# A change to a kernel

A Trainium2 kernel in Tile for eight cores. Each change is traced through the code before it is run; then its result is given, and at the end why.

## The inputs

From the reference program:

~~~python
D_MODEL = 1024
BATCH = 1
SEQ = 512
DEPTH = 1
HEAD_DIM = 64
A_HEADS = 8
DIL_PATTERNS = ((128, 1), (512, 4), (2048, 16))
DIL_BLOCK = 128
B_HEADS = 8
B_KV_HEADS = 2
B_GROUP = B_HEADS // B_KV_HEADS
CMP_LEN = 32
CMP_STRIDE = 16
CMP_HIDDEN = 128
SEL_BLOCK = 64
SEL_TOPN = 16
SEL_Q_CHUNK = 64
CMP_OVERLAP = (1.0, 2.0, 2.0, 2.0, 1.0)
WIN_LEN = 512
WIN_BLOCK = 128
N_BRANCH = 3
REL_BUCKETS = 32
REL_MAX_DIST = 2048
N_HEADS_TOTAL = A_HEADS + B_HEADS
FFN_HIDDEN = ((-(-8 * D_MODEL // 3)) + 255) // 256 * 256
RMS_EPS = 1e-6
A_WIDTH = A_HEADS * HEAD_DIM
B_WIDTH = B_HEADS * HEAD_DIM
KV_WIDTH = B_KV_HEADS * HEAD_DIM
GATE_WIDTH = B_HEADS * N_BRANCH
IN_SPLITS = (A_WIDTH, A_WIDTH, A_WIDTH, B_WIDTH, KV_WIDTH, KV_WIDTH, KV_WIDTH, KV_WIDTH, KV_WIDTH, KV_WIDTH, GATE_WIDTH)
IN_WIDTH = sum(IN_SPLITS)
SCALE = HEAD_DIM ** -0.5
kernel_name = "hybrid_dilated_nsa_layer"
_drawn_inputs = setup_float32
def setup_float32(seed: int = 0) -> dict:
    key = jax.random.key(0)
    ks = jax.random.split(key, 18)
    f32 = jnp.float32
    nrm = lambda k, shape, scale: jax.random.normal(k, shape, f32) * scale
    return {
        "x": nrm(ks[0], (BATCH, SEQ, D_MODEL), 1.0),
        "norm1_g": 1.0 + nrm(ks[1], (DEPTH, D_MODEL), 0.02),
        "w_in": nrm(ks[2], (DEPTH, D_MODEL, IN_WIDTH), D_MODEL ** -0.5),
        "rel_bias": nrm(ks[3], (REL_BUCKETS, N_HEADS_TOTAL), 0.1),
        "cmp_pos": nrm(ks[4], (DEPTH, CMP_LEN, HEAD_DIM), 0.2),
        "cmp_k_w1": nrm(ks[5], (DEPTH, CMP_LEN, HEAD_DIM, CMP_HIDDEN), (CMP_LEN * HEAD_DIM) ** -0.5),
        "cmp_k_b1": nrm(ks[6], (DEPTH, CMP_HIDDEN), 0.02),
        "cmp_k_w2": nrm(ks[7], (DEPTH, CMP_HIDDEN, HEAD_DIM), CMP_HIDDEN ** -0.5),
        "cmp_v_w1": nrm(ks[8], (DEPTH, CMP_LEN, HEAD_DIM, CMP_HIDDEN), (CMP_LEN * HEAD_DIM) ** -0.5),
        "cmp_v_b1": nrm(ks[9], (DEPTH, CMP_HIDDEN), 0.02),
        "cmp_v_w2": nrm(ks[10], (DEPTH, CMP_HIDDEN, HEAD_DIM), CMP_HIDDEN ** -0.5),
        "w_out": nrm(ks[11], (DEPTH, A_WIDTH + B_WIDTH, D_MODEL), (A_WIDTH + B_WIDTH) ** -0.5),
        "norm2_g": 1.0 + nrm(ks[12], (DEPTH, D_MODEL), 0.02),
        "w_gate": nrm(ks[13], (DEPTH, D_MODEL, FFN_HIDDEN), D_MODEL ** -0.5),
        "w_up": nrm(ks[14], (DEPTH, D_MODEL, FFN_HIDDEN), D_MODEL ** -0.5),
        "w_down": nrm(ks[15], (DEPTH, FFN_HIDDEN, D_MODEL), FFN_HIDDEN ** -0.5),
        "norm_f_g": 1.0 + nrm(ks[16], (D_MODEL,), 0.02),
    }
def setup_float32(seed=0):
    import zlib
    import numpy as np
    out = dict(_drawn_inputs(seed))
    spreads = {}
    factors = {'norm1_g': 8.0,
     'rel_bias': 4.379,
     'cmp_k_b1': 8.0,
     'cmp_v_b1': 46.999,
     'norm2_g': 3.979,
     'norm_f_g': 8.154}
    for name, (base, spread) in spreads.items():
        noise = np.random.default_rng([zlib.crc32(name.encode()), seed]).standard_normal(out[name].shape)
        drawn = base * np.exp(spread * noise) if base else spread * noise
        out[name] = jnp.asarray(drawn.astype(out[name].dtype))
    for name, factor in factors.items():
        out[name] = (out[name] * factor).astype(out[name].dtype)
    return out
def setup_inputs():
    return {k: jnp.asarray(v).astype(jnp.bfloat16) for k, v in setup_float32(0).items()}
~~~

## The kernel

This version passes the check below. Parts that the changes do not touch are left out, as marked.

~~~python
import contextlib
import math
import numpy as np
import ml_dtypes
import concourse.bass as bass
from concourse import mybir
BF = mybir.dt.bfloat16
F32 = mybir.dt.float32
FH = mybir.dt.float16
AF = mybir.ActivationFunctionType
ALU = mybir.AluOpType
AX = mybir.AxisListType
# ... lines 13 to 15 left out
def input_shard_spec():
    return {
# ... lines 18 to 22 left out
        "w_down": (None, ALL, None),
# ... lines 24 to 33 left out
def _consts():
    bf = ml_dtypes.bfloat16
    ident = np.eye(128, dtype=np.float32)
# ... lines 37 to 44 left out
    lnc = np.log(np.maximum(mu, 1)).astype(np.float16)
    perm = np.zeros((128, 128), np.float32)
    perm[np.arange(128), (np.arange(128) % 32) * 4 + np.arange(128) // 32] = 1.0
    cb = np.concatenate([ident, perm], axis=1).astype(bf)
# ... lines 49 to 54 left out
    cf = np.concatenate([mk, pm, pm4], axis=1).astype(np.float32)
# ... lines 56 to 61 left out
    return cb, cf, hot, lnc, sel.reshape(2, 96, 768)
def kernel(tc, ins, outs):
# ... lines 64 to 70 left out
    x = ins["x"][0]
    w_in = ins["w_in"][0].rearrange("(k p) n -> p k n", p=128)
    with tc.sbuf_pool(name="sb", bufs=1) as sb, tc.psum_pool(name="ps", bufs=8) as pp:
        mall = [sb.tile([128, 8, 32], BF, name=f"mall{h}") for h in range(2)]
        hall = [sb.tile([128, 8, 256], BF, name=f"hall{h}") for h in range(2)]
        rcv = [[sb.tile([128, 8, 128], BF, name=f"rcv{h}{b}") for b in range(2)] for h in range(2)]
# ... lines 77 to 80 left out
        bufs = [t[:] for t in (*mall, *hall, *rcv[0], *rcv[1], *yall, hids, *rall, *kvall)]
        with tc.collective(replica_groups=GROUPS, shared_outs=bufs, sems=18) as cc:
            _body(tc, nc, ins, outs, sb, pp, cc, mall, hall, rcv, yall, hids, rall, cbd, cfd, hotd, lncd, seld, kvall, x, w_in)
def _body(tc, nc, ins, outs, sb, pp, cc, mall, hall, rcv, yall, hids, rall, cbd, cfd, hotd, lncd, seld, kvall, x, w_in):
    def bank(name):
        return pp.tile([128, 512], F32, name=name, tag="b")
    def bankb(name):
        return pp.tile([128, 1024], BF, name=name, tag="b")
    def exchange(i, out, in_, **kw):
        n = cc.remote_dma_broadcast_einops(out[:], in_, remote_sem=cc.sems[i], **kw)
        cc.wait_inc(cc.sems[i], n, acquire=[out[:]])
    dma = nc.sync.dma_start
    V, A, G, T = nc.vector, nc.scalar, nc.gpsimd, nc.tensor
# ... lines 94 to 97 left out
    cf = sb.tile([128, 380], F32, name="cf")
    hot = sb.tile([34, 640], BF, name="hot")
    lnc = sb.tile([128, 512], FH, name="lnc")
# ... lines 101 to 104 left out
    ident, perm = cb[:, 0:128], cb[:, 128:256]
    for i in range(4):
        dma(out=xs[:, i, :], in_=x[128 * i:128 * i + 128, :])
    A.dma_start(out=cb[:], in_=cbd[:])
# ... lines 109 to 111 left out
    G.memset(qtr[:], 0.25)
    A.dma_start(out=graw[0:8, :], in_=ins["norm1_g"][0].rearrange("(k p) -> k p", p=128))
    gpid = nc.gpsimd.partition_id()
    G.dma_start(out=tab[0:32, :].unsqueeze(2), in_=ins["rel_bias"].rearrange("b (a h) -> b a h", a=2)[:, :, bass.ds(gpid, 1)])
    G.dma_start(out=hot[:], in_=hotd[:])
    eps = sb.tile([128, 1], F32, name="eps")
    rc3 = sb.tile([128, 4, 3], F32, name="rc3")
    hpart = sb.tile([128, 64], F32, name="hpart")
    G.memset(eps[:], 1e-6)
    G.memset(rc3[:], 1.0)
    G.memset(hpart[:], 0.0)
    for a, nm in enumerate(("k", "v")):
        G.dma_start(out=posn[:, 64 * a:64 * a + 64], in_=ins["cmp_pos"][0])
    G.dma_start(out=graw2[:], in_=ins["norm2_g"][0].rearrange("(k p) -> k p", p=128))
    for a, nm in enumerate(("k", "v")):
        G.dma_start(out=b1r[64 * a:64 * a + 1, :], in_=ins[f"cmp_{nm}_b1"][0:1])
        G.dma_start(out=w2[:, a, :], in_=ins[f"cmp_{nm}_w2"][0])
    G.memset(tab[32:34, :], 1.0)
    G.memset(tab[32:34, 1:2], 0.0)
    G.memset(tab[32:33, 1:2], 1.0)
    pid = nc.sync.partition_id()
    grp = pid // 4
    gq = gpid % 4
    wgt, wgs = {}, {}
    for nm, n in (("A", 128), ("B", 64), ("G", 3), ("V", 64), ("C", 96)):
# ... lines 137 to 139 left out
    def load_w(nm, c0, off, n=64):
        dma(out=wgt[nm][:, :, c0:c0 + n], in_=w_in[:, :, bass.ds(off, n)])
    load_w("C", 0, 2048 + pid * 96, 96)
    load_w("A", 0, pid * 64)
    load_w("A", 64, 512 + pid * 64)
    wm = sb.tile([128, 512], BF, name="wm")
    V.memset(wm[:], 1.0)
    dummy = sb.tile([128, 4], F32, name="dummy")
    onesf = sb.tile([128, 128], F32, name="onesf")
    G.memset(onesf[:], 1.0)
    A.activation(dummy[:, 2:3], wm[:, 0:1], AF.Abs_reciprocal_sqrt)
    warm = bank("warm")
    for _ in range(6):
        T.matmul(warm[:], lhsT=wm[:, 0:128], rhs=wm[:], start=True, stop=True)
    qa = sb.tile([64, 512], FH, name="qa")
    ka = sb.tile([64, 512], FH, name="ka")
    qs = sb.tile([64, 512], FH, name="qs")
    qw = sb.tile([128, 512], FH, name="qw")
    k2 = sb.tile([128, 512], FH, name="k2")
    va = sb.tile([128, 4, 3, 64], BF, name="va")
    g12 = sb.tile([128, 16], F32, name="g12")
    xT = sb.tile([128, 8, 512], BF, name="xT")
    ss = sb.tile([128, 4], F32, name="ss")
    diag = sb.tile([128, 4, 128], FH, name="diag")
    junk2 = sb.tile([128, 128], BF, name="junk2")
# ... lines 165 to 171 stand in the diff
        c = slice(128 * i, 128 * i + 128)
        for k in range(8):
            T.matmul(gr[:, 0:128], lhsT=xT[:, k, c], rhs=xT[:, k, c], start=(k == 0), stop=(k == 7))
    def gram_post(i):
        V.tensor_tensor_reduce(out=junk2[:], in0=grs[i][:, 0:128], in1=ident, scale=1.0, scalar=0.0, op0=ALU.mult, op1=ALU.add, accum_out=ss[:, i:i + 1])
        A.activation(rc3[:, i, 0:1], ss[:, i:i + 1], AF.Abs_reciprocal_sqrt, scale=1.0 / 1024, bias=eps[:])
        A.activation(diag[:, i, :], ident, AF.Copy, scale=rc3[:, i, 0:1])
# ... lines 179 to 181 left out
    def spread(h):
        rp = bank("rp")
        for i in range(2):
            T.matmul(rp[:, 128 * i:128 * i + 128], lhsT=wm[:, 0:128], rhs=diag[:, 2 * h + i, :], start=True, stop=True)
        A.copy(out=rb[:, 256 * h:256 * h + 256], in_=rp[:, 0:256])
    def scale_w(eng, nm, c0=0, c1=None):
        c1 = c1 or wgt[nm].shape[2]
        n = c1 - c0
        eng.tensor_tensor(out=wgs[nm][:, :, c0:c1], in0=wgt[nm][:, :, c0:c1], in1=g12[:, 0:8].unsqueeze(2).to_broadcast([128, 8, n]), op=ALU.mult)
    def spin(n):
        sp = bank("spin")
        for _ in range(n):
            T.matmul(sp[:, 0:256], lhsT=wm[:, 0:128], rhs=wm[:, 0:256], start=True, stop=True)
    def x_turn(i):
        for b in range(2):
            pt = bankb("pt")
            for kk in range(4):
                k = 4 * b + kk
                T.transpose(pt[:, kk * 128:kk * 128 + 128], xs[:, i, k * 128:k * 128 + 128], ident)
            dst = xT[:, 4 * b:4 * b + 4, 128 * i:128 * i + 128]
            src = pt[:, 0:512].rearrange("p (k t) -> p k t", k=4)
            if i < 3 and b == 0:
                A.copy(out=dst, in_=src)
            else:
                V.tensor_copy(out=dst, in_=src)
    bps = []
    def bias_mm():
        bps.append(bank("fp"))
        bps.append(bank("fq"))
        T.matmul(bps[0][0:2, 0:320], lhsT=tab[:, :], rhs=hot[:, 0:320], start=True, stop=True)
        T.matmul(bps[1][0:2, 0:320], lhsT=tab[:, :], rhs=hot[:, 320:640], start=True, stop=True)
    def bias_copy():
# ... lines 214 to 228 stand in the diff
    kvm = sb.tile([96, 2, 256], FH, name="kvm")
    kvev = {}
    def kv_own(h):
        kp = bank("kp")
        for k in range(8):
            T.matmul(kp[0:96, 0:256], lhsT=wC[:, k, :], rhs=xT[:, k, 256 * h:256 * h + 256], start=(k == 0), stop=(k == 7))
        kvev[h] = V.tensor_tensor(out=kvm[:, h, :], in0=kp[0:96, 0:256], in1=rb[0:96, 256 * h:256 * h + 256], op=ALU.mult)
        exchange(14 + h, kvall[h][0:96], kvm[:, h, :], repeat="R p f -> S p R f")
    x_turn(0)
    x_turn(1)
    gp = bankb("gp")
    T.transpose(gp[:, 0:8], graw[0:8, :], ident[0:8, 0:8])
    V.tensor_copy(out=g12[:, 0:8], in_=gp[:, 0:8])
# ... lines 242 to 253 left out
    scale_w(G, "A", 64, 128)
    scale_w(G, "B")
# ... lines 256 to 258 left out
    A.activation(dummy[:, 3:4], rc3[:, 3, 0:1], AF.Exp)
    load_w("V", 0, 1024 + pid * 64)
    w1 = sb.tile([128, 8, 128], BF, name="w1")
    for a, nm in enumerate(("k", "v")):
        dma(out=w1[64 * a:64 * a + 64], in_=ins[f"cmp_{nm}_w1"][0].rearrange("l d h -> d l h"))
    dma(out=cf[:, 124:380], in_=cfd[:, 124:380])
    scale_w(G, "V")
    def after(dep, why, *insts):
        for ins in insts:
            tc.add_manual_dep(ins.ins, dep.ins.name, mybir.DependencyInfo(mybir.DependencyClass.Sync, mybir.DependencyReason.DATA), reason=why)
    for a in range(2):
        src = fs[a:a + 1, :]
        st = dma(out=strips[:, a, :], in_=bass.AP(tensor=src.tensor, offset=src.offset + 127, ap=[list(src.ap[0]), [-1, 128], [1, 512]]))
        after(kvev[1], "the strips queue behind the exchange of keys and values", st)
    dma(out=lnc[:], in_=lncd[:])
    load_w("G", 0, 2816 + pid * 3, 3)
    dma(out=cf[:, 0:124], in_=cfd[:, 0:124])
    xr = sb.tile([128, 2, 256], BF, name="xr")
# ... lines 277 to 283 stand in the diff
    gf = sb.tile([128, 256], BF, name="gf")
    R_OFF = (0, 128, 384, 768)
    lg = {u: sb.tile([128, 1280], F32, name="lg" + u) for u in "asw"}
    nm4 = {u: sb.tile([128, 4], F32, name="nm" + u) for u in "asw"}
    den = {u: sb.tile([128, 4], F32, name="den" + u) for u in "asw"}
    P = {u: sb.tile([128, 1280], BF, name="P" + u) for u in "asw"}
    PT = {u: sb.tile([128, 1280], BF, name="PT" + u) for u in "asw"}
    dg = {u: sb.tile([128, 4, 128], FH, name="dg" + u) for u in "asw"}
    gate = sb.tile([128, 4, 3], F32, name="gate")
    GB = {"a": strips[:, 0, :], "s": strips[:, 1, :], "w": strips[:, 1, :]}
    QK = {"a": (qa[:], ka[:]), "s": (qs[:], k2[0:64]), "w": (qw[64:128], k2[64:128])}
    sbk = {}
    def scores(us, *tiles):
        bs = [bank("s" + u) for u in us]
        o = 0
        for i in tiles:
            n = 128 * (i + 1)
            for u, b in zip(us, bs):
                q, k = QK[u]
                T.matmul(b[:, o:o + n], lhsT=q[:, i * 128:i * 128 + 128], rhs=k[:, 0:n], start=True, stop=u != "a")
                if u == "a":
                    T.matmul(b[:, o:o + n], lhsT=ident, rhs=lnc[:, 384 - 128 * i:512], start=False, stop=True)
                sbk[u, i] = b[:, o:o + n]
            o += n
    def soft_v(u, i):
        n = 128 * (i + 1)
        r = R_OFF[i]
        V.tensor_tensor_reduce(out=lg[u][:, r:r + n], in0=sbk[u, i], in1=GB[u][:, 384 - 128 * i:512],
                               scale=-1.0, scalar=3.0e38, op0=ALU.add, op1=ALU.min, accum_out=nm4[u][:, i:i + 1])
    def soft_a(u, i):
        n = 128 * (i + 1)
        r = R_OFF[i]
        A.activation(P[u][:, r:r + n], lg[u][:, r:r + n], AF.Exp, scale=-1.0, bias=nm4[u][:, i:i + 1], accum_out=den[u][:, i:i + 1])
    def soft(us, i):
        for u in us:
            soft_v(u, i)
            soft_a(u, i)
    def recip(u, h):
        hs = slice(2 * h, 2 * h + 2)
        V.reciprocal(den[u][:, hs], den[u][:, hs])
    def scl(u, i, eng=None):
        c = "asw".index(u)
        eng = eng or V
        if u == "a":
            eng.tensor_scalar(out=dg[u][:, i, :], in0=ident, scalar1=den[u][:, i:i + 1], scalar2=None, op0=ALU.mult)
        else:
            eng.tensor_scalar(out=dg[u][:, i, :], in0=ident, scalar1=den[u][:, i:i + 1], scalar2=gate[:, i, c:c + 1], op0=ALU.mult, op1=ALU.mult)
    def norm(u, h):
        recip(u, h)
        scl(u, 2 * h)
        scl(u, 2 * h + 1)
    tbk = {}
    def turn(u, h):
        for js in ((0, 1),) if h == 0 else ((0, 1), (2, 3)):
            b = bank("t" + u)
            o = 0
            for j in js:
                for i in range(max(j, 2 * h), 2 * h + 2):
                    r = R_OFF[i] + 128 * j
                    T.matmul(b[:, o:o + 128], lhsT=P[u][:, r:r + 128], rhs=dg[u][:, i, :], start=True, stop=True)
                    o += 128
            tbk[u, h, js[0]] = b[:, 0:o]
    def turned(u, h, j0, act=True):
        src = tbk[u, h, j0]
        p0 = P_OFF[h, j0]
        dst = PT[u][:, p0:p0 + src.shape[1]]
        if act:
            A.copy(out=dst, in_=src)
        else:
            V.tensor_copy(out=dst, in_=src)
    kcv = sb.tile([128, 528], FH, name="kcv")
    kq = sb.tile([128, 8, 31], FH, name="kq")
    post = sb.tile([128, 8], FH, name="post")
    gt = sb.tile([128, 2, 31], F32, name="gt")
    ge = sb.tile([128, 2, 31], FH, name="ge")
    hsum = sb.tile([128, 2, 32], F32, name="hsum")
    pct = sb.tile([31, 512], BF, name="pct")
# ... lines 361 to 363 left out
    cs = sb.tile([128, 4, 31], F32, name="cs")
    cmx = sb.tile([128, 4], F32, name="cmx")
    cden = sb.tile([128, 4], F32, name="cden")
    pc = sb.tile([128, 4, 31], F32, name="pc")
    pg = sb.tile([128, 4, 31], F32, name="pg")
    pcn = sb.tile([128, 4, 31], BF, name="pcn")
    pvb = [None, None]
    mts = [None, None]
    def take(ua, ub, h):
        ps = bank("take")
        for i in range(2):
            for a, u in enumerate((ua, ub)):
                T.matmul(ps[64 * a:64 * a + 64, 0:256], lhsT=sel[:, u, i, :], rhs=kvall[h][0:96, R_KV[u] + i, :],
                         start=(i == 0), stop=(i == 1), tile_position=(0, 64 * a))
        return ps[:, 0:256]
    def v_side(j):
        o = 192 * (j % 2)
        for k in range(8):
            T.matmul(pvb[j // 2][:, o:o + 64], lhsT=xT[:, k, j * 128:j * 128 + 128], rhs=wV[:, k, :], start=(k == 0), stop=(k == 7))
        for a, u in enumerate((3, 5)):
            for i in range(2):
                T.matmul(pvb[j // 2][:, o + 64 + 64 * a:o + 128 + 64 * a], lhsT=kvall[j // 2][0:96, R_KV[u] + i, (j % 2) * 128:(j % 2) * 128 + 128], rhs=sel[:, u, i, :],
                         start=(i == 0), stop=(i == 1))
    def v_evac(h):
# ... lines 388 to 398 stand in the diff
        def one(u, j, first, last):
            o = max(128 * j - 256 * h, 0)
            p0 = P_OFF[h, j]
            half = 0 if u == "a" else 64
            T.matmul(mt[half:half + 64, o:256], lhsT=va[:, j, "asw".index(u), :], rhs=PT[u][:, p0:p0 + 256 - o],
                     start=first, stop=last, tile_position=(0, half))
        for j in range(nj):
            one("a", j, j == 0, j == nj - 1)
            one("s", j, j == 0, False)
        for j in range(nj):
            one("w", j, False, False)
    def send_mix(h):
        T.matmul(mts[h][64:128, 0:256], lhsT=vct[:], rhs=pct[:, 256 * h:256 * h + 256], start=False, stop=True, tile_position=(0, 64))
        ev = (V.tensor_copy if h else A.copy)(out=mixT[:, h, :], in_=mts[h][:, 0:256])
        exchange(h, mall[h], mixT[:, h, :], rearrange="R p (S f) -> S p R f")
        return ev
    p2 = [bank("p2") for _ in range(2)]
    for k in range(8):
        for h in range(2):
            T.matmul(p2[h][64 * h:64 * h + 64, 0:256], lhsT=wB[:, k, :], rhs=xT[:, k, 256 * h:256 * h + 256],
                     start=(k == 0), stop=(k == 7), tile_position=(0, 64 * h))
    def q_evac(h):
# ... lines 421 to 427 stand in the diff
    A.copy(out=post[:], in_=pp_[:, 0:8])
    A.copy(out=g12[:, 8:16], in_=pp_[:, 40:48])
    q_evac(0)
    p4 = take(0, 1, 0)
# ... lines 432 to 451 stand in the diff
            r = slice(64 * a, 64 * a + 64)
# ... lines 453 to 557 stand in the diff
        A.activation(junk[:], src, AF.Square, accum_out=s1[:])
        return s1
    def rstd_of(s1, nm, m0=124, fill=(), mid=None):
        mp = bank("mp" + nm)
        T.matmul(mp[:, 0:1], lhsT=cf[:, m0:m0 + 128], rhs=s1[:], start=True, stop=True)
        if mid:
            mid()
        return newton_rsqrt(mp[:, 0:1], fill)
# ... lines 566 to 569 left out
    def newton_rsqrt(src, fill=()):
        fill = list(fill)
        def gap():
            if fill:
                fill.pop(0)()
        V.tensor_scalar(out=nv[:], in0=src, scalar1=1.0e-6, scalar2=None, op0=ALU.add)
        gap()
        V.tensor_scalar(out=ng[:].bitcast(I32), in0=nv[:].bitcast(I32), scalar1=1, scalar2=None, op0=ALU.arith_shift_right)
        gap()
        V.tensor_scalar(out=ng[:].bitcast(I32), in0=ng[:].bitcast(I32), scalar1=-1, scalar2=0x5F3759DF, op0=ALU.mult, op1=ALU.add)
        for _ in range(2):
            gap()
            V.scalar_tensor_tensor(out=na[:], in0=ng[:], scalar=nv[:], in1=ng[:], op0=ALU.mult, op1=ALU.mult)
            gap()
            V.tensor_scalar(out=na[:], in0=na[:], scalar1=-0.5, scalar2=1.5, op0=ALU.mult, op1=ALU.add)
            gap()
            V.tensor_tensor(out=ng[:], in0=ng[:], in1=na[:], op=ALU.mult)
        for f in fill:
# ... lines 588 to 590 left out
    hT = sb.tile([128, 2, 256], BF, name="hT")
    hps = [None, None]
    def out_proj(h, rs):
        if rs[0] == 0:
            hps[h] = bank("hp")
            T.matmul(hps[h][:, 0:256], lhsT=ident, rhs=xr[:, h, :], start=True, stop=False)
        hp = hps[h]
        for r in rs:
            for q in range(4):
                T.matmul(hp[32 * q:32 * q + 32, 0:256], lhsT=mall[h][:, r, :], rhs=wo[:, r, 256 * q:256 * q + 256],
# ... lines 601 to 603 left out
            s1 = sumsq(hp[:, 0:256], f"n2{h}")
            return s1
    rsel = [sb.tile([128, 32], F32, name=f"rsel{h}") for h in range(2)]
    rmine = [sb.tile([128, 32], F32, name=f"rmine{h}") for h in range(2)]
    def norm_raw(h):
# ... lines 609 to 631 stand in the diff
    turned("s", 1, 2)
    turn("w", 1)
    turned("w", 1, 0)
    turned("w", 1, 2)
    turn("a", 1)
    turned("a", 1, 0, False)
    turned("a", 1, 2)
    A.activation(dummy[:, 1:2], PT["a"][:, 0:1], AF.Silu, scale=0.0)
    def rstd_send(h):
        rp = bank("rp")
        T.matmul(rp[:, 0:32], lhsT=onesf[:], rhs=rsel[h][:], start=True, stop=True)
        V.tensor_copy(out=rmine[h][:], in_=rp[:, 0:32])
        exchange(16 + h, rall[h], rmine[h][:], repeat="R p f -> S p R f")
    act = sb.tile([128, 2, 3, 256], BF, name="act")
    sg = sb.tile([128, 2, 3, 256], BF, name="sg")
    part = [[sb.tile([128, 8, 32, 4], BF, name=f"part{h}{b}") for b in range(2)] for h in range(2)]
    fps = {}
    def ffn_mm(h, m, i, ks=range(8)):
        if ks[0] == 0:
            fps[h, m, i] = bank("gu"[i] + "p")
        ps = fps[h, m, i]
        w = (wg, wu)[i]
        for k in ks:
            off = (k % 2) * 128 + (k // 2) * 32
            T.matmul(ps[:, 0:256], lhsT=w[:, k, m * 128:m * 128 + 128], rhs=hall[h][:, :, off:off + 32], start=(k == 0), stop=(k == 7))
# ... lines 657 to 659 left out
    def act_parts(h, m):
        def f1():
            V.tensor_tensor(out=gs[:, m, :], in0=fps[h, m, 0][:, 0:256], in1=rbh[h], op=ALU.mult)
            A.activation(sg[:, h, m, :], gs[:, m, :], AF.Silu)
        def f2():
            (G if h else V).tensor_tensor(out=sr[:, m, :], in0=sg[:, h, m, :], in1=rbh[h], op=ALU.mult)
        def f3():
            V.tensor_tensor(out=act[:, h, m, :], in0=fps[h, m, 1][:, 0:256], in1=sr[:, m, :], op=ALU.mult)
        return f1, f2, f3
    def silu(h, m, src, n=128):
        V.tensor_tensor(out=gs[0:n, m, :], in0=src, in1=rbh[h][0:n], op=ALU.mult)
# ... lines 671 to 685 stand in the diff
            for i in range(2):
                T.matmul(ur[64 * i:64 * i + 64, 0:128], lhsT=wu[:, k, 256:320], rhs=hall[h][:, 4 * i:4 * i + 4, off:off + 32], tile_position=(0, 64 * i), **st)
        g = silu(h, 2, gr[0:96, 0:256], 96)
        def acts():
            V.tensor_tensor(out=act[64:96, h, 2, :], in0=gr[96:128, 0:256], in1=g[64:96], op=ALU.mult)
            for i in range(2):
# ... lines 692 to 698 stand in the diff
                for u in dps:
                    c = u * 256 + b * 128
                    for m in ms:
                        mw = 96 if m == 2 else 128
                        T.matmul(dps[u][:, 0:256], lhsT=wd[0:mw, m, c:c + 128], rhs=act[0:mw, h, m, :], start=(m == 2), stop=(m == 1))
            for u in dps:
                dst = part[h][b][:, :, :, u].rearrange("p r t -> p (r t)")
                src = dps[u][:, 0:256]
# ... lines 707 to 714 stand in the diff
    tot, sst = {}, [sb.tile([128, 2], F32, name=f"sst{h}") for h in range(2)]
    tsb = sb.tile([128, 256], F32, name="tsb")
    tg = sb.tile([128, 256], F32, name="tg")
    def total(h, b):
        t = tot[h, b] = bank("tot")[:, 0:128]
        T.matmul(t, lhsT=perm, rhs=hn[:, h, 128 * b:128 * b + 128], start=True, stop=False)
        for r in range(8):
            T.matmul(t, lhsT=rcv[h][b][:, r, :], rhs=ident, start=False, stop=(r == 7))
# ... lines 723 to 726 left out
    def reduce_pool(b):
        x_ = rcv[0][b]
        G.tensor_tensor(out=tr4[:], in0=x_[:, 0:4, :], in1=x_[:, 4:8, :], op=ALU.add)
        G.tensor_tensor(out=tr2[:], in0=tr4[:, 0:2, :], in1=tr4[:, 2:4, :], op=ALU.add)
        G.tensor_tensor(out=red[:, b, :], in0=tr2[:, 0, :], in1=tr2[:, 1, :], op=ALU.add)
    def reduce_dve(b):
        with nc.allow_low_precision(reason="the engine adds in f32; only the stored sum of eight bf16 terms is f16"):
            V.tensor_reduce(out=red[:, b, :], in_=rcv[0][b][:].rearrange("p r c -> p c r"), axis=AX.X, op=ALU.add)
    def total0():
        t = bank("tot")
        for b in range(2):
            c = slice(128 * b, 128 * b + 128)
            T.matmul(t[:, c], lhsT=perm, rhs=hn[:, 0, c], start=True, stop=False)
            T.matmul(t[:, c], lhsT=red[:, b, :], rhs=ident, start=False, stop=True)
        A.activation(junk[:], t[:, 0:256], AF.Square, accum_out=sst[0][:, 0:1])
        A.copy(out=tsb[:], in_=t[:, 0:256])
        mps[0] = bank("mpf")
    mps = {}
    def final_mm(h, b):
        if b == 0:
            mps[h] = bank("mpf")
        T.matmul(mps[h][:, 0:1], lhsT=cf[:, 252:380], rhs=sst[h][:, b:b + 1], start=(b == 0), stop=(b == 1))
    def final(h, fill=()):
        if h == 0:
            r0 = newton_rsqrt(mps[h][:, 0:1], fill)
            V.scalar_tensor_tensor(out=y[:, 0, :], in0=tsb[:], scalar=r0[:], in1=gf[:], op0=ALU.mult, op1=ALU.mult)
        else:
            r0 = sb.tile([128, 1], F32, name="rf")
            V.tensor_tensor(out=tg[:, 128:256], in0=tot[1, 1], in1=gf[:, 128:256], op=ALU.mult)
            A.activation(r0[:], mps[h][:, 0:1], AF.Abs_reciprocal_sqrt, bias=eps[:])
            V.tensor_scalar(out=y[:, 1, 128:256], in0=tg[:, 128:256], scalar1=r0[:], scalar2=None, op0=ALU.mult)
            A.activation(y[:, 1, 0:128], tg[:, 0:128], AF.Copy, scale=r0[:])
        for i, sem, ps in ((0, 6, slice(0, 128)),) if h == 0 else [(1 + i, (7, 11, 12, 13)[i], slice(32 * i, 32 * i + 32)) for i in range(4)]:
            n = cc.remote_dma_broadcast_einops(yall[i][ps], y[ps, h, :], remote_sem=cc.sems[sem], repeat="R p f -> S p R f")
            cc.wait_inc(cc.sems[sem], n, acquire=[yall[i][ps]])
# ... lines 762 to 789 stand in the diff
    reduce_pool(0)
    ffn_mm(1, 0, 0)
    b1()
    b2()
    ffn_mm(1, 1, 0)
    total0()
    acts1()
    c1()
    c2()
    ffn_mm(1, 0, 1, range(0, 5))
    T.matmul(mps[0][:, 0:1], lhsT=cf[:, 252:380], rhs=sst[0][:, 0:1], start=True, stop=True)
    ffn_mm(1, 0, 1, range(5, 8))
    ffn_mm(1, 1, 1)
    final(0, fill=[nop, nop, b3, nop, nop, c3])
    A.activation(dummy[:, 2:3], sg[:, 1, 1, 0:1], AF.Abs_reciprocal_sqrt, scale=0.0, bias=eps[:])
    down(1, 0)
    evac = down(1, 1)
    first = dma(out=ov[0], in_=yall[0][:])
    tc.add_manual_dep(first.ins, evac.ins.name, mybir.DependencyInfo(mybir.DependencyClass.Sync, mybir.DependencyReason.DATA),
                      reason="the store stays behind the last exchange of partial sums")
    total(1, 0)
    V.tensor_tensor(out=tg[:, 0:128], in0=tot[1, 0], in1=gf[:, 0:128], op=ALU.mult)
# ... lines 812 to 816 left out
~~~

## The check

Each version is built for the chip and then run in the instruction-level simulator with its race detector on. The run must end, and the outputs must be finite and agree with the reference within bounds. A version can fail by a data race, a semaphore race, a deadlock, NaN or inf, wrong values, a read of memory that it has not written, or a refusal by the build. The simulator fills memory that was never written with NaN and refuses most reads of bytes that still belong to an earlier tile. Tile gives a tile its slot at its first write; tiles of one tag take their slots in the order in which the code first writes them, while other ready work may be reordered; a deadlock over slots is found when the kernel is built.

## Change 1, to the kernel above

~~~diff
--- before.py
+++ after.py
@@ -165,7 +165,8 @@
     rb = sb.tile([128, 512], F32, name="rb")
     fs = sb.tile([2, 640], BF, name="fs")
     strips = sb.tile([128, 2, 512], BF, name="strips")
-    vgrp = nc.vector.partition_id() // 4
+    vpid = nc.vector.partition_id()
+    vgrp, vq = vpid // 4, vpid % 4
     grs = {}
     def gram_mm(i):
         gr = grs[i] = bank("gram")
@@ -214,15 +215,12 @@
         A.copy(out=fs[:, 0:320], in_=bps[0][0:2, 0:320])
         A.copy(out=fs[:, 320:640], in_=bps[1][0:2, 0:320])
     p1s = {}
-    def proj1_mm(h):
+    def proj1_mm(h, ks=range(8)):
         c = slice(256 * h, 256 * h + 256)
-        p1s[h] = bank("p1")
-        for k in range(8):
+        if ks[0] == 0:
+            p1s[h] = bank("p1")
+        for k in ks:
             T.matmul(p1s[h][:, 0:256], lhsT=wA[:, k, :], rhs=xT[:, k, c], start=(k == 0), stop=(k == 7))
-    def proj1_ev(h):
-        c = slice(256 * h, 256 * h + 256)
-        V.scalar_tensor_tensor(out=qa[:, c], in0=p1s[h][0:64, 0:256], scalar=0.125, in1=rb[0:64, c], op0=ALU.mult, op1=ALU.mult)
-        V.tensor_tensor(out=ka[:, c], in0=p1s[h][64:128, 0:256], in1=rb[64:128, c], op=ALU.mult)
     load_w("B", 0, 1536 + pid * 64)
     sel = sb.tile([96, 6, 2, 64], FH, name="sel")
     dma(out=sel[:].rearrange("p u i d -> p (u i d)"), in_=seld[bass.ds(grp, 1)].rearrange("a p f -> (a p) f"))
@@ -277,7 +275,7 @@
     wo = sb.tile([128, 8, 1024], BF, name="wo")
     wov = ins["w_out"][0].rearrange("(a r p) n -> a p r n", a=2, p=64)
     def load_wo(c):
-        return G.dma_start(out=wo[64 * (c % 2):64 * (c % 2) + 64, 4 * (c // 2):4 * (c // 2) + 4], in_=wov[c % 2][:, 4 * (c // 2):4 * (c // 2) + 4])
+        return dma(out=wo[64 * (c % 2):64 * (c % 2) + 64, 4 * (c // 2):4 * (c // 2) + 4], in_=wov[c % 2][:, 4 * (c // 2):4 * (c // 2) + 4])
     wgu = sb.tile([128, 8, 736], BF, name="wgu")
     wg, wu = wgu[:, :, 0:352], wgu[:, :, 384:736]
     wd = sb.tile([128, 3, 1024], BF, name="wd")
@@ -388,11 +386,14 @@
         A.copy(out=va[:, 2 * h:2 * h + 2, 1:3, :], in_=pvb[h][:, 0:384].rearrange("p (j u d) -> p j u d", j=2, u=3)[:, :, 1:3, :])
         for j in range(2):
             A.activation(va[:, 2 * h + j, 0, :], pvb[h][:, 192 * j:192 * j + 64], AF.Copy, scale=rc3[:, 2 * h + j, 0:1])
-    def cmp_turn():
-        pct_ps = bankb("pct")
-        for i in range(4):
-            T.transpose(pct_ps[0:31, i * 128:i * 128 + 128], pcn[:, i, :], ident)
-        V.tensor_copy(out=pct[:], in_=pct_ps[0:31, 0:512])
+    pct_ps = [None]
+    def cmp_turn(h):
+        if h == 0:
+            pct_ps[0] = bankb("pct")
+        c = slice(256 * h, 256 * h + 256)
+        for i in range(2 * h, 2 * h + 2):
+            T.transpose(pct_ps[0][0:31, i * 128:i * 128 + 128], pcn[:, i, :], ident)
+        V.tensor_copy(out=pct[:, c], in_=pct_ps[0][0:31, c])
     def pv(h):
         mt = mts[h] = bank("mt")
         nj = 2 * h + 2
@@ -421,7 +422,6 @@
         c, r = slice(256 * h, 256 * h + 256), slice(64 * h, 64 * h + 64)
         V.scalar_tensor_tensor(out=qs[:, c], in0=p2[h][r, 0:256], scalar=0.125, in1=rb[r, c], op0=ALU.mult, op1=ALU.mult)
         V.scalar_tensor_tensor(out=qw[64:128, c], in0=p2[h][r, 0:256], scalar=0.125, in1=rb[r, c], op0=ALU.mult, op1=ALU.mult)
-    load_wo(0)
     pp_ = bankb("posp")
     T.transpose(pp_[:, 0:8], posn[:], ident[0:8, 0:8])
     T.transpose(pp_[:, 40:48], graw2[:], ident[0:8, 0:8])
@@ -432,20 +432,18 @@
     A.copy(out=kcv[:, 0:256], in_=p4)
     p3 = take(2, 4, 0)
     A.copy(out=k2[:, 0:256], in_=p3)
-    proj1_mm(0)
+    def kq_add(n0, n1):
+        V.tensor_tensor(out=kq[:, :, n0:n1], in0=kcv[:, bass.ds(vq * 8 + 16 * n0, 16 * (n1 - n0))].rearrange("p (n l) -> p l n", l=16)[:, 0:8, :],
+                        in1=post[:].unsqueeze(2).to_broadcast([128, 8, n1 - n0]), op=ALU.add)
+    proj1_mm(0, range(0, 5))
+    kq_add(0, 15)
     q_evac(1)
     p4 = take(0, 1, 1)
     A.copy(out=kcv[:, 256:512], in_=p4)
-    proj1_ev(0)
-    G.tensor_tensor(out=kq[:], in0=kcv[:, bass.ds(gq * 8, 496)].rearrange("p (n l) -> p l n", l=16)[:, 0:8, :],
-                    in1=post[:].unsqueeze(2).to_broadcast([128, 8, 31]), op=ALU.add)
-    p3 = take(2, 4, 1)
-    A.copy(out=k2[:, 256:512], in_=p3)
+    proj1_mm(0, range(5, 8))
+    kq_add(15, 31)
     scores("sw", 0, 1)
-    pvb[0] = bank("pv")
-    v_side(0)
-    soft("sw", 0)
-    soft("s", 1)
+    V.scalar_tensor_tensor(out=qa[:, 0:256], in0=p1s[0][0:64, 0:256], scalar=0.125, in1=rb[0:64, 0:256], op0=ALU.mult, op1=ALU.mult)
     hb = [bank("hb") for _ in range(2)]
     for l in range(8):
         for a in range(2):
@@ -453,105 +451,93 @@
             T.matmul(hb[a][:, 0:31], lhsT=w1[r, l, :], rhs=kq[r, l, :], start=(l == 0), stop=False)
     for a in range(2):
         T.matmul(hb[a][:, 0:31], lhsT=b1r[64 * a:64 * a + 1, :], rhs=qtr[64 * a:64 * a + 1, 0:31], start=False, stop=True)
+    soft("s", 0)
     for a in range(2):
-        V.tensor_copy(out=hpart[:, 32 * a:32 * a + 31], in_=hb[a][:, 0:31])
+        hev0 = V.tensor_copy(out=hpart[:, 32 * a:32 * a + 31], in_=hb[a][:, 0:31])
     exchange(8, hids, hpart[:], repeat="R p f -> S p R f")
+    p3 = take(2, 4, 1)
+    V.tensor_tensor(out=ka[:, 0:256], in0=p1s[0][64:128, 0:256], in1=rb[64:128, 0:256], op=ALU.mult)
+    proj1_mm(1)
+    soft("w", 0)
+    soft("sw", 1)
+    A.copy(out=k2[:, 256:512], in_=p3)
     scale_w(G, "G")
-    for c in range(1, 4):
-        load_wo(c)
+    after(hev0, "the loads queue behind the exchange of hidden units", *[load_wo(c) for c in range(4)],
+          *[dma(out=xr[32 * q:32 * q + 32, h, :], in_=x[bass.ds(pid * 32 + 256 * h, 32), 256 * q:256 * q + 256]) for h in range(2) for q in range(4)])
     wgv = ins["w_gate"][0].rearrange("(k p) n -> p k n", p=128)
     wuv = ins["w_up"][0].rearrange("(k p) n -> p k n", p=128)
-    G.dma_start(out=wg, in_=wgv)
-    for h in range(2):
-        for q in range(4):
-            dma(out=xr[32 * q:32 * q + 32, h, :], in_=x[bass.ds(pid * 32 + 256 * h, 32), 256 * q:256 * q + 256])
-    soft("w", 1)
-    proj1_mm(1)
-    scores("a", 0, 1)
-    proj1_ev(1)
     gg = bank("gg")
     for i in range(4):
         for k in range(8):
             T.matmul(gg[:, 3 * i:3 * i + 3], lhsT=xT[:, k, 128 * i:128 * i + 128], rhs=wG[:, k, :], start=(k == 0), stop=(k == 7))
+    scores("a", 0, 1)
     V.tensor_reduce(out=hsum[:].rearrange("p a n -> p (a n)"), in_=hids[:, bass.ds(vgrp * 4, 4), :].rearrange("p r n -> p n r"), axis=AX.X, op=ALU.add)
     gx = hsum[:, :, 0:31]
     recip("s", 0)
     V.scalar_tensor_tensor(out=gt[:], in0=gx, scalar=0.044715, in1=gx, op0=ALU.mult, op1=ALU.mult)
-    soft_v("a", 0)
+    recip("w", 0)
     V.scalar_tensor_tensor(out=gt[:], in0=gt[:], scalar=1.0, in1=gx, op0=ALU.add, op1=ALU.mult)
     A.activation(gt[:], gt[:], AF.Tanh, scale=0.7978845608028654)
     V.tensor_tensor(out=gate[:], in0=gg[:, 0:12].rearrange("p (i c) -> p i c", i=4), in1=rc3[:, :, 0:1].to_broadcast([128, 4, 3]), op=ALU.mult)
     A.activation(gate[:], gate[:], AF.Tanh, scale=0.5)
+    V.scalar_tensor_tensor(out=ge[:], in0=gt[:], scalar=1.0, in1=gx, op0=ALU.add, op1=ALU.mult)
+    V.tensor_scalar(out=gate[:], in0=gate[:], scalar1=0.5, scalar2=0.5, op0=ALU.mult, op1=ALU.add)
+    soft_v("a", 0)
     soft_a("a", 0)
-    soft_v("a", 1)
-    V.scalar_tensor_tensor(out=ge[:], in0=gt[:], scalar=1.0, in1=gx, op0=ALU.add, op1=ALU.mult)
-    soft_a("a", 1)
-    V.tensor_scalar(out=gate[:], in0=gate[:], scalar1=0.5, scalar2=0.5, op0=ALU.mult, op1=ALU.add)
-    v_side(1)
-    spin(3)
+    for i in range(2):
+        scl("s", i, G)
+    for i in range(2):
+        scl("w", i, G)
+    spin(2)
     ckv = bank("ckv")
     T.matmul(ckv[0:64, 0:31], lhsT=w2[:, 0, :], rhs=ge[:, 0, :], start=True, stop=True)
     T.matmul(ckv[0:31, 64:128], lhsT=ge[:, 1, :], rhs=w2[:, 1, :], start=True, stop=True)
-    spin(2)
-    scl("s", 0)
-    scl("s", 1)
+    pvb[0] = bank("pv")
+    v_side(0)
+    soft_v("a", 1)
+    soft_a("a", 1)
     V.tensor_scalar(out=kct[:], in0=ckv[0:64, 0:31], scalar1=0.5, scalar2=None, op0=ALU.mult)
     A.mul(vct[:], ckv[0:31, 64:128], 0.5)
-    turn("s", 0)
-    turned("s", 0, 0)
     sc = bank("sc")
     for i in range(4):
         T.matmul(sc[:, i * 31:i * 31 + 31], lhsT=qs[:, i * 128:i * 128 + 128], rhs=kct[:], start=True, stop=True)
-    recip("w", 0)
-    scl("w", 0)
-    scl("w", 1)
-    spin(2)
+    turn("s", 0)
+    turned("s", 0, 0)
+    v_side(1)
+    spin(4)
+    V.tensor_tensor(out=cs[:], in0=sc[:, 0:124].rearrange("p (i n) -> p i n", i=4), in1=cf[:, 0:124].rearrange("p (i n) -> p i n", i=4), op=ALU.add)
+    V.tensor_reduce(out=cmx[:], in_=cs[:], axis=AX.X, op=ALU.max)
+    V.scalar_tensor_tensor(out=cs[:], in0=cmx[:].unsqueeze(2).to_broadcast([128, 4, 31]), scalar=-1.0e29, in1=cs[:], op0=ALU.max, op1=ALU.subtract)
+    A.activation(pc[:], cs[:], AF.Exp, scale=-1.0)
+    v_evac(0)
+    G.tensor_tensor(out=pg[:], in0=pc[:], in1=gate[:, :, 0:1].to_broadcast([128, 4, 31]), op=ALU.mult)
+    recip("a", 0)
+    scl("a", 0)
+    scl("a", 1)
+    scores("sw", 2)
     turn("w", 0)
     turned("w", 0, 0)
-    scores("sw", 2)
-    V.tensor_tensor(out=cs[:], in0=sc[:, 0:124].rearrange("p (i n) -> p i n", i=4), in1=cf[:, 0:124].rearrange("p (i n) -> p i n", i=4), op=ALU.add)
-    recip("a", 0)
-    V.tensor_reduce(out=cmx[:], in_=cs[:], axis=AX.X, op=ALU.max)
-    scl("a", 0)
-    V.scalar_tensor_tensor(out=cs[:], in0=cmx[:].unsqueeze(2).to_broadcast([128, 4, 31]), scalar=-1.0e29, in1=cs[:], op0=ALU.max, op1=ALU.subtract)
-    scl("a", 1)
     turn("a", 0)
-    A.activation(pc[:], cs[:], AF.Exp, scale=-1.0)
-    soft_v("s", 2)
     turned("a", 0, 0)
-    v_evac(0)
     V.tensor_reduce(out=cden[:], in_=pc[:], axis=AX.X, op=ALU.add)
-    V.tensor_tensor(out=pg[:], in0=pc[:], in1=gate[:, :, 0:1].to_broadcast([128, 4, 31]), op=ALU.mult)
     V.tensor_scalar(out=cden[:], in0=cden[:], scalar1=1.0e-30, scalar2=None, op0=ALU.max)
     V.reciprocal(cden[:], cden[:])
     V.tensor_tensor(out=pcn[:], in0=pg[:], in1=cden[:].unsqueeze(2).to_broadcast([128, 4, 31]), op=ALU.mult)
-    soft_a("s", 2)
     pvb[1] = bank("pv")
+    V.scalar_tensor_tensor(out=qa[:, 256:512], in0=p1s[1][0:64, 0:256], scalar=0.125, in1=rb[0:64, 256:512], op0=ALU.mult, op1=ALU.mult)
+    spin(2)
+    cmp_turn(0)
+    pv(0)
+    mev = send_mix(0)
+    V.tensor_tensor(out=ka[:, 256:512], in0=p1s[1][64:128, 0:256], in1=rb[64:128, 256:512], op=ALU.mult)
+    soft("s", 2)
+    cmp_turn(1)
+    v_side(2)
     scores("sw", 3)
-    v_side(2)
-    spin(3)
-    soft_v("w", 2)
-    cmp_turn()
-    pv(0)
-    soft_a("w", 2)
-    mev = send_mix(0)
+    soft("w", 2)
     soft("s", 3)
-    after(mev, "the load queues behind the exchange of mixed heads", dma(out=wu, in_=wuv))
+    after(mev, "the load queues behind the exchange of mixed heads", dma(out=wg, in_=wgv))
     soft_v("w", 3)
-    v_side(3)
-    ab = {i: bank("sa")[:, 0:128 * (i + 1)] for i in (2, 3)}
-    for i in (2, 3):
-        T.matmul(ab[i], lhsT=ident, rhs=lnc[:, 384 - 128 * i:512], start=True, stop=False)
-    for i in (2, 3):
-        T.matmul(ab[i], lhsT=qa[:, i * 128:i * 128 + 128], rhs=ka[:, 0:128 * (i + 1)], start=False, stop=True)
-        sbk["a", i] = ab[i]
-    soft_a("w", 3)
-    soft("a", 2)
-    soft("a", 3)
-    recip("s", 1)
-    recip("w", 1)
-    scl("w", 2, G)
-    scl("w", 3, G)
     junk = sb.tile([128, 256], BF, name="junk")
     def sumsq(src, nm):
         s1 = sb.tile([128, 1], F32, name="s1" + nm)
@@ -609,23 +595,34 @@
         ht = bank("ht")
         for b in range(2):
             T.matmul(ht[:, b * 128:b * 128 + 128], lhsT=hn[:, h, b * 128:b * 128 + 128], rhs=ident, start=True, stop=True)
-        V.tensor_tensor(out=hT[:, h, :].rearrange("p (b q t) -> p b q t", b=2, q=4), in0=ht[:, 0:256].rearrange("p (b q t) -> p b q t", b=2, q=4),
+        ev = V.tensor_tensor(out=hT[:, h, :].rearrange("p (b q t) -> p b q t", b=2, q=4), in0=ht[:, 0:256].rearrange("p (b q t) -> p b q t", b=2, q=4),
                         in1=g12[:, 8:16].rearrange("p (q b) -> p b q", q=4).unsqueeze(3).to_broadcast([128, 2, 4, 32]), op=ALU.mult)
         exchange(2 + h, hall[h], hT[:, h, :], repeat="R p f -> S p R f")
+        return ev
     def norm_r(h, s1, fill=(), mid=None):
         r2 = rstd_of(s1, f"n2{h}", fill=fill, mid=mid)
         V.tensor_scalar(out=rsel[h][:], in0=cf[:, 124:156], scalar1=r2[:], scalar2=256.0, op0=ALU.mult, op1=ALU.mult)
+    soft_a("w", 3)
     s0 = out_proj(0, range(0, 8))
+    v_side(3)
+    ab = {i: bank("sa")[:, 0:128 * (i + 1)] for i in (2, 3)}
+    for i in (2, 3):
+        T.matmul(ab[i], lhsT=ident, rhs=lnc[:, 384 - 128 * i:512], start=True, stop=False)
+    for i in (2, 3):
+        T.matmul(ab[i], lhsT=qa[:, i * 128:i * 128 + 128], rhs=ka[:, 0:128 * (i + 1)], start=False, stop=True)
+        sbk["a", i] = ab[i]
+    hev = norm_raw(0)
+    soft("a", 2)
+    soft("a", 3)
+    recip("s", 1)
+    recip("w", 1)
     scl("s", 2)
-    norm_raw(0)
+    scl("w", 2, G)
+    scl("w", 3, G)
+    after(hev, "the load queues behind the exchange of rows", dma(out=wu, in_=wuv))
     scl("s", 3)
     spin(3)
     v_evac(1)
-    G.tensor_copy(out=wgu[:, :, 352:384], in_=wu[:, :, 320:352])
-    G.dma_start(out=wd[:, 0:2, :], in_=ins["w_down"][0][0:256].rearrange("(m p) n -> p m n", p=128))
-    G.dma_start(out=wd[0:96, 2, :], in_=ins["w_down"][0][256:352])
-    gsrc = ins["norm_f_g"][:]
-    G.dma_start(out=gf[:], in_=bass.AP(tensor=gsrc.tensor, offset=gsrc.offset, ap=[[0, 32], [256, 4], [1, 256]]))
     norm_r(0, s0, fill=[lambda: recip("a", 1), lambda: scl("a", 2), lambda: scl("a", 3)])
     turn("s", 1)
     turned("s", 1, 0)
@@ -671,15 +668,13 @@
         A.activation(sg[0:n, h, m, :], gs[0:n, m, :], AF.Silu)
         V.tensor_tensor(out=sr[0:n, m, :], in0=sg[0:n, h, m, :], in1=rbh[h][0:n], op=ALU.mult)
         return sr[:, m, :]
-    def ffn_rest(h, mid=None):
+    def ffn_rest(h):
         gr, ur = bank("gr"), bank("ur")
         for k in range(8):
             off = (k % 2) * 128 + (k // 2) * 32
             x_ = hall[h][:, :, off:off + 32]
             st = dict(start=(k == 0), stop=(k == 7))
             T.matmul(gr[:, 0:256], lhsT=wgu[:, k, 256:384], rhs=x_, **st)
-        if mid:
-            mid()
         for k in range(8):
             off = (k % 2) * 128 + (k // 2) * 32
             st = dict(start=(k == 0), stop=(k == 7))
@@ -692,7 +687,7 @@
                 c = slice(128 * i, 128 * i + 128)
                 V.tensor_tensor(out=act[0:64, h, 2, c], in0=ur[64 * i:64 * i + 64, 0:128], in1=g[0:64, c], op=ALU.mult)
         return acts
-    def down(h, b, step=2):
+    def down(h, b, step=2, lazy=None):
         for u2 in range(0, 4, step):
             dps = {u: bank("dp") for u in range(u2, u2 + step)}
             for ms in ((2, 0), (1,)):
@@ -707,8 +702,16 @@
                 if u % 2:
                     evac = A.copy(out=dst, in_=src)
                 else:
-                    V.tensor_copy(out=dst, in_=src)
-        exchange(((4, 5), (9, 10))[h][b], rcv[h][b], part[h][b][:].rearrange("p r t q -> p (r t q)"), rearrange="R p (S f) -> S p R f")
+                    one = lambda dst=dst, src=src: V.tensor_copy(out=dst, in_=src)
+                    if lazy is None:
+                        one()
+                    else:
+                        lazy.append(one)
+        send = lambda: exchange(((4, 5), (9, 10))[h][b], rcv[h][b], part[h][b][:].rearrange("p r t q -> p (r t q)"), rearrange="R p (S f) -> S p R f")
+        if lazy is None:
+            send()
+        else:
+            lazy.append(send)
         return evac
     y = sb.tile([128, 2, 256], BF, name="y")
     ov = outs[0][0].rearrange("(h r t) (q f) -> h (t q) r f", h=2, t=32, q=4)
@@ -762,28 +765,38 @@
             if h:
                 (A.dma_start if i % 2 == 0 else dma)(out=ov[h][ps], in_=yall[i][ps])
     def second():
-        rstd_send(0)
         pv(1)
         send_mix(1)
-    ffn_rest(0, second)()
+    nop = lambda: None
     ffn_mm(0, 0, 0)
+    rstd_send(0)
+    ffn_mm(0, 1, 0)
+    second()
+    G.tensor_copy(out=wgu[:, :, 352:384], in_=wu[:, :, 320:352])
+    G.dma_start(out=wd[:, 0:2, :], in_=ins["w_down"][0][0:256].rearrange("(m p) n -> p m n", p=128))
+    G.dma_start(out=wd[0:96, 2, :], in_=ins["w_down"][0][256:352])
+    gsrc = ins["norm_f_g"][:]
+    G.dma_start(out=gf[:], in_=bass.AP(tensor=gsrc.tensor, offset=gsrc.offset, ap=[[0, 32], [256, 4], [1, 256]]))
     a1, a2, a3 = act_parts(0, 0)
+    f1, f2, f3 = act_parts(0, 1)
     a1()
+    f1()
+    acts0 = ffn_rest(0)
+    a2()
+    f2()
+    ffn_mm(0, 0, 1)
+    acts0()
+    a3()
     s1_ = out_proj(1, range(0, 8))
-    ffn_mm(0, 0, 1)
-    f1, f2, f3 = act_parts(0, 1)
-    nop = lambda: None
-    a2()
-    a3()
+    ffn_mm(0, 1, 1)
+    f3()
     norm_raw(1)
-    def mid():
-        ffn_mm(0, 1, 0)
-        ffn_mm(0, 1, 1)
-    norm_r(1, s1_, fill=[nop, nop, f1, nop, nop, f2, f3], mid=mid)
     down(0, 0)
+    ev1 = []
+    norm_r(1, s1_, fill=[nop, nop, lambda: ev1[0](), nop, nop, lambda: ev1[1]()], mid=lambda: down(0, 1, lazy=ev1))
+    ev1[2]()
+    acts1 = ffn_rest(1)
     rstd_send(1)
-    down(0, 1)
-    acts1 = ffn_rest(1)
     reduce_dve(1)
     b1, b2, b3 = act_parts(1, 0)
     c1, c2, c3 = act_parts(1, 1)
~~~

### Trace

1. The diff hunk by hunk.
- Partition id: `vpid` and `vq` become registers on V.
- `proj1_mm(h, ks)`: split over k, bank `p1` allocated at k=0; `proj1_ev` goes and its reads are inlined.
- `load_wo`: queue moves from G to sync; the early `load_wo(0)` goes.
- `cmp_turn(h)`: one `pct` bank in two halves.
- `kq_add`: V writes `kq` in two column pieces of `kcv`.
- Middle part: reordered `soft`, `scl`, `turn`, `v_side`, `scores`; `scl("s")`, `scl("w")` and `pg` go to G; loads of `wo`, `xr`, `wg` wait on `hev0` and `mev`.
- `norm_raw` returns `ev`; `out_proj(0)` moves up; `wu` waits on `hev`.
- `ffn_rest` loses `mid`; `down` gains `lazy`.
- Tail: order of `rstd_send`, `ffn_mm`, `ffn_rest`, `down`, `norm_r` altered; semaphores 2–5, 16, 17 and buffers `hall`, `rall`, `rcv` are concerned.

2. `kq_add(0, 15)` runs when only `kcv[:, 0:256]` is written. Does it read beyond? The slice starts at `vq * 8`, at most 24; the last element used is 24 + 14·16 + 7 = 255, since l is cut to 0:8. `kq_add(15, 31)` starts at most at 264 and ends at 264 + 15·16 + 7 = 511. The slice bound is 520 within 528. Columns 512 and up are not touched. Both pieces fill `kq[:, :, 0:31]` before the `hb` matmuls. Closed by the 0:8 cut.

3. `proj1_mm(0, range(0, 5))` then `range(5, 8)`: start at k=0, stop at k=7, both in bank `p1`. `q_evac` and `take` use other banks between the pieces. The Trainium skill's PSUM page says a start clears bits only in the bank it writes, so the open group survives. `qa[:, 0:256]` and `ka[:, 0:256]` are both written before `scores("a", 0, 1)`; `qa[:, 256:512]` and `ka[:, 256:512]` before `ab`. Every old product of `proj1_ev` has a writer.

4. Pool of eight banks, tag "b", counted in code order. After `scores("sw", 0, 1)` and `hb`: p1, ss, sw, hb, hb = 5. After `take(2, 4, 1)` and `proj1_mm(1)`: ss, sw, p3, p1 = 4. At `pvb[0]`: p1, sa, ckv, pv = 4. `pvb[1] = bank("pv")` takes no slot until `v_side(2)`. At `pv(0)`: p1, ss, sw, pct, mt = 5. At `ab`: pv, sa, sa = 3, plus `ht`. In the tail `norm_r(1)` holds mp, then dp 0, 1, 2, 3 = 5, since `lazy` leaves dp0 and dp2 unread until the fill; one more for hp at most. No point reaches eight, so code order itself always frees a slot.

5. `cmp_turn(0)` writes columns 0:256 of `pct`, V copies, `cmp_turn(1)` transposes to 256:512 of the same bank. Could T write during the V read? Tile serializes two engines on one bank within a tensor. `send_mix(0)` reads `pct[:, 0:256]`, written by half 0; `send_mix(1)` comes after half 1.

6. G operands: `scl("s", i, G)` reads `ident`, `den`, `gate` and writes `dg`, all SBUF; `pg` reads `pc` and `gate`, SBUF. Legal as to memory space, since PSUM is barred from that engine and these operands are all SBUF. `recip("s", 0)` and `recip("w", 0)` follow `soft("sw", 1)`, and the gate's final form precedes both scalings.

7. Loads. `wo` and `xr` wait on `hev0`, `wg` on `mev`, `wu` on `hev`. `mev` does not need `wo`, and `hev` needs `wo` and `xr`, which stand earlier on the sync queue. The copy into `wgu[:, :, 352:384]` now comes after `second()` and before `ffn_rest(0)`, its first reader; `wd` is loaded before `down(0, 0)`. Names resolve.

8. `lazy` list. `down(0, 1, lazy=ev1)` appends the copies of u=0 and u=2 and then `send`: three items. `rstd_of` calls `mid()` before `newton_rsqrt`, so `ev1[0]` and `ev1[1]` exist when the fill calls them. The gaps number 2 + 2·3 = 8; fill positions 2 and 5 are reached. `ev1[2]()` sends after both copies and both A copies are traced. Default arguments freeze `dst` and `src`. Closed.

9. `rall` for h=0. `rstd_send(0)` holds `exchange(16 + h, rall[h], rmine[h][:], ...)`, and inside it `cc.wait_inc(cc.sems[i], n, acquire=[out[:]])`. The first uses of `rbh[0]` are `a1()` and `f1()`, then `silu` in `ffn_rest(0)`. All come after `rstd_send(0)`. `ffn_mm` does not read `rbh`. Good for h=0.

10. `rall` for h=1. The tail reads:
`ev1[2]()`
`acts1 = ffn_rest(1)`
`rstd_send(1)`
Does `ffn_rest(1)` need the factor before it returns? Its body, not the deferred `acts`, holds `g = silu(h, 2, gr[0:96, 0:256], 96)`. That runs at the call: `V.tensor_tensor(out=gs[0:n, m, :], in0=src, in1=rbh[h][0:n], op=ALU.mult)`, and then once more `in1=rbh[h][0:n]` for `sr`. Before the change `rstd_send(1)` stood ahead of `down(0, 1)` and `ffn_rest(1)`, so the acquire preceded these reads.

11. What is `rbh[1]`? Its definition is left out. Printed facts bound it: it broadcasts per-token scale over 256 columns, as `rall` receives 8 × 32 from `rmine`; the sole printed exchange of those scales is `rstd_send`. The users `act_parts` and `silu` stand among definitions that precede `rstd_send(0)`, and no call between `rstd_send(1)` and the uses does a copy from `rall[1]` in print. Any form, view or copy, has its data from exchange 17. In the new order that exchange, and its acquire, is traced after the reads.

12. Could scheduling rescue it? Tile derives dependencies from access history in traced order. At the trace of `silu(1, ...)` no acquire of `rall[1]` on semaphore 17 exists, so there is no wait on semaphore 17; the later acquire becomes an access that follows the reads. On the V queue, `V.tensor_copy(out=rmine[1][:], ...)` is also later in the code than the two multiplies. So this core's own contribution is not sent when the multiply reads, and the bytes of its slice have not been written by anyone. The other cores run the same code and are in the same position.

13. Consequence: V reads 96 partitions × 256 columns of `rall[1]` that never received data. Those bytes hold the NaN fill. Another core's remote write into the same bytes is also unordered with this read, so a race exists beside it; on like-timed cores the read meets empty memory first.

14. Weighing. Steps 2 to 9 close. Step 10 gives a read ahead of its only producer, certain in traced order, with no semaphore that could hold it. It should show as a use of memory never written; NaN further on or a race report are its lesser forms. The forecast is a failure by the unwritten read of the h=1 row scale.

Verdict before the run: it reads memory that it has not written, or goes out of bounds (chance of passing: 6 in 100).

### Result

The version read memory that it had not written, or went out of bounds.

~~~text
concourse.bass_interp.WorkerFailure: Worker process crashed during simulation: 1 (exit code 1), 3 (exit code 1), 4 (exit code 1), 6 (exit code 1)
Worker 1 raised RuntimeError: Attempt to read data for sbuf tensor rall1_117 (id: 23) accessed memory that's uninitialized
(The other workers' errors are in this exception's `raised`, and on stderr.)
~~~

## Trying a fix

Step 10 found it: "rall1_117" is `rall[1]`, read through `rbh[1]` by `silu` inside `acts1 = ffn_rest(1)` before `rstd_send(1)` traces exchange 17. Workers 1, 3, 4 and 6 are listed. The send must precede that call; `rstd_send(0)` already precedes `a1()`.

~~~diff
--- before.py
+++ after.py
@@ -796,6 +796,6 @@
     norm_r(1, s1_, fill=[nop, nop, lambda: ev1[0](), nop, nop, lambda: ev1[1]()], mid=lambda: down(0, 1, lazy=ev1))
     ev1[2]()
+    rstd_send(1)
     acts1 = ffn_rest(1)
-    rstd_send(1)
     reduce_dve(1)
     b1, b2, b3 = act_parts(1, 0)
~~~

`norm_r(1)` has already written `rsel[1]`, so `rstd_send(1)` can run, and both multiplies by `rbh[1]` in `silu` then wait for the count on semaphore 17. Bank `rp` is taken before `gr` and `ur` and freed by one V copy; the deferred copies of the `dp` banks are already traced, so eight banks suffice. The residual risk is a second fault hidden behind the crash, perhaps in the last exchanges. A pass is likely. Chance of passing: 88 in 100.

The patched version passed the check.

The run confirms the reorder, and that no second fault lay behind the crash in this check; the patched version was not run on a chip. The patch cures the fault: both multiplies now wait for the acquired count. It keeps `down(0, 1)` inside `norm_r(1)` and gives up only the code order that put the matmuls of `ffn_rest(1)` ahead of the `rp` matmul. "The send must precede that call" is too strong: moving `silu` into `acts` would also put its reads after the send.

## Why change 1 failed

The deciding rule comes from the tools: by default, as here, `cc.wait_inc` executes nothing, and of this core's reads and writes of the `acquire=` buffer only those that come later in the code wait for the count. Before the change `rstd_send(1)` stood ahead of `down(0, 1)` and `ffn_rest(1)`, which protected the same `silu` lines.

A chip could go wrong too (not run): the code gives these multiplies no wait for the count on semaphore 17, so they could scale by whatever the buffer held.

The trace in hindsight. The forecast was right. Step 10 decided it: "That runs at the call" separates the immediate `silu` from the deferred `acts`.

Step 4's count at `norm_r(1)` is one too high in code order: the A copy that frees `dp` 1 is traced before `dp` 2 and 3 are written. Its conclusion, fewer than eight, stands.

Step 11 rests on the left-out definition of `rbh`; the tensor name in the message and the passing run of the patched version support it. Step 12's "So this core's own contribution is not sent" takes code order for schedule order; the missing wait alone suffices. Step 13's "like-timed cores" is a guess.

The first result settles that the read met unwritten bytes. The race beside it was not reported; the patched version puts the acquire ahead of that read.

To carry over. When a change moves the exchange that fills a shared buffer past a helper that returns a closure, check which reads of that buffer run in the helper's own body. A read or a write of the buffer traced before the `acquire` gets no wait from it, whether or not a closure is involved.
